# A change to a kernel

A Trainium2 kernel in Tile for eight cores. Each change is traced through the code before it is run; then its result is given, and at the end why.

## The inputs

From the reference program:

~~~python
D_MODEL = 1024
BATCH = 1
SEQ = 2048
DEPTH = 1
D_SSM = D_MODEL
SSM_HEAD_DIM = 64
SSM_HEADS = D_SSM // SSM_HEAD_DIM
SSM_GROUPS = 2
SSM_STATE = 128
CONV_WIDTH = 5
CHUNK = 128
D_XBC = D_SSM + 2 * SSM_GROUPS * SSM_STATE
ATTN_HEAD_DIM = 64
ATTN_HEADS = D_MODEL // ATTN_HEAD_DIM
ATTN_KV_HEADS = 4
D_ATTN = ATTN_HEADS * ATTN_HEAD_DIM
D_KV = ATTN_KV_HEADS * ATTN_HEAD_DIM
WINDOW = 128
BLOCK = 128
D_MIX = D_SSM + D_ATTN
D_FF = 4 * D_MODEL
EPS = 1e-6
IN_SIZES = (D_SSM, D_XBC, 2 * SSM_HEADS, D_ATTN, D_KV, D_KV)
D_IN = sum(IN_SIZES)
IN_OFFSETS = tuple(int(o) for o in np.cumsum(IN_SIZES)[:-1])
kernel_name = "hybrid_ssd_swa_encoder_layer"
_drawn_inputs = setup_float32
def setup_float32(seed: int = 0) -> dict:
    key = jax.random.key(0)
    ks = jax.random.split(key, 18)
    f32 = jnp.float32
    nrm = lambda k, shape, scale: jax.random.normal(k, shape, f32) * scale
    gain = lambda k, shape: 1.0 + 0.05 * jax.random.normal(k, shape, f32)
    dt0 = jnp.exp(jax.random.uniform(ks[5], (DEPTH, 2, SSM_HEADS), f32,
                                     jnp.log(1e-3), jnp.log(1e-1)))
    dt_bias = dt0 + jnp.log(-jnp.expm1(-dt0))
    a_log = jnp.log(jax.random.uniform(ks[6], (DEPTH, 2, SSM_HEADS), f32, 1.0, 16.0))
    return {
        "x": nrm(ks[0], (BATCH, SEQ, D_MODEL), 1.0),
        "norm_mix_pre": gain(ks[1], (DEPTH, D_MODEL)),
        "w_in": nrm(ks[2], (DEPTH, D_MODEL, D_IN), D_MODEL ** -0.5),
        "conv_w": nrm(ks[3], (DEPTH, CONV_WIDTH, D_XBC), CONV_WIDTH ** -0.5),
        "conv_b": nrm(ks[4], (DEPTH, D_XBC), 0.01),
        "dt_bias": dt_bias,
        "a_log": a_log,
        "d_skip": gain(ks[7], (DEPTH, SSM_HEADS)),
        "ssm_norm": gain(ks[8], (DEPTH, D_SSM)),
        "attn_sink": nrm(ks[9], (DEPTH, ATTN_HEADS), 0.5),
        "w_out": nrm(ks[10], (DEPTH, D_MIX, D_MODEL), D_MIX ** -0.5),
        "norm_mix_post": gain(ks[11], (DEPTH, D_MODEL)),
        "norm_mlp_pre": gain(ks[12], (DEPTH, D_MODEL)),
        "w_up": nrm(ks[13], (DEPTH, D_MODEL, D_FF), D_MODEL ** -0.5),
        "w_down": nrm(ks[14], (DEPTH, D_FF, D_MODEL), D_FF ** -0.5),
        "norm_mlp_post": gain(ks[15], (DEPTH, D_MODEL)),
    }
def setup_float32(seed=0):
    import zlib
    import numpy as np
    out = dict(_drawn_inputs(seed))
    spreads = {}
    factors = {'conv_b': 4.877, 'd_skip': 3.48, 'attn_sink': 8.0}
    for name, (base, spread) in spreads.items():
        noise = np.random.default_rng([zlib.crc32(name.encode()), seed]).standard_normal(out[name].shape)
        drawn = base * np.exp(spread * noise) if base else spread * noise
        out[name] = __import__('jax').numpy.asarray(drawn.astype(out[name].dtype))
    for name, factor in factors.items():
        out[name] = (out[name] * factor).astype(out[name].dtype)
    return out
def setup_inputs():
    return {k: jnp.asarray(v).astype(jnp.bfloat16) for k, v in setup_float32(0).items()}
~~~

## The kernel

This version passes the check below.

~~~python
import numpy as np
import ml_dtypes
import concourse.bass as bass
import concourse.tile as tile
from concourse import mybir
from concourse.libnrt import PhysicalAddress, get_dma_mask_from_physical, logical_to_physical_core_id
AF = mybir.ActivationFunctionType
OP = mybir.AluOpType
BF = mybir.dt.bfloat16
FH = mybir.dt.float16
F32 = mybir.dt.float32
EPS = 1e-6
D = 1024
NH = 16
def input_shard_spec():
    return {}
def _consts():
    i = np.arange(128)
    le = (i[:, None] <= i[None, :]).astype(np.float64)
    ge = (i[:, None] >= i[None, :]).astype(np.float64)
    lt = (i[:, None] < i[None, :]).astype(np.float64)
    gt = (i[:, None] > i[None, :]).astype(np.float64)
    cb = np.eye(128).astype(ml_dtypes.bfloat16)
    ch = np.concatenate([gt, lt, le, ge, np.ones((128, 128))], 1).astype(np.float16)
    q = i[:, None]
    k = np.arange(384)[None, :]
    dist = np.abs(k - 128 - q)
    pc = np.zeros((8, 128, 2, 384), np.float32)
    fl = np.ones((8, 128, 20), np.float32)
    for r in range(8):
        for c in range(2):
            key = (2 * r + c) * 128 + k - 128
            ok = (dist <= 128) & (key >= 0) & (key < 2048)
            pc[r, :, c] = np.where(ok, -dist, -(2.0 ** 30))
    for h in range(NH):
        slope = 2.0 ** (-8.0 * (h + 1) / NH)
        fl[:, (h % 2) * 64:(h % 2) * 64 + 64, 4 + h // 2] = 0.125 / slope
    fl[:, :, 12:] = -0.5
    fl[0, :, 0] = 0.0
    fl[7, :, 3] = 0.0
    return cb, ch, pc.astype(ml_dtypes.bfloat16), fl
def kernel(tc, ins, outs):
    nc = tc.nc
    V, S, G, T = nc.vector, nc.scalar, nc.gpsimd, nc.tensor
    cbn, chn, pcn, fln = _consts()
    cb_d = nc.inline_tensor(cbn, "c_bf")
    ch_d = nc.inline_tensor(chn, "c_fh")
    pc_d = nc.inline_tensor(pcn, "c_dist")
    fl_d = nc.inline_tensor(fln, "c_flag")
    from contextlib import ExitStack
    st = ExitStack()
    wp = st.enter_context(tc.tile_pool(name="w", bufs=6))
    cp = st.enter_context(tc.tile_pool(name="const", bufs=1))
    ps = st.enter_context(tc.psum_pool(name="ps", bufs=8))
    NB = {"pj": 2, "s": 2, "pt": 2, "sd": 2}
    def psum(tag, shape, dt=F32, name="ps"):
        return ps.tile(shape, dt, name=name, tag=tag, bufs=NB[tag])
    def flat(ap):
        return ap.rearrange("p a b -> p (a b)")
    p_small = st.enter_context(tc.tile_pool(name="small", bufs=4))
    p1c = ExitStack()
    p1 = p1c.enter_context(tc.tile_pool(name="p1", bufs=1))
    p1r = p1c.enter_context(tc.tile_pool(name="p1r", bufs=2))
    wi, wo, wu, wd = ins["w_in"][0], ins["w_out"][0], ins["w_up"][0], ins["w_down"][0]
    def w_load(src, n, name):
        k = src.shape[0] // 128
        t = wp.tile([128, k, n], BF, name=name, tag="w")
        nc.sync.dma_start(out=t[:], in_=src.rearrange("(c p) n -> p c n", p=128))
        return t
    hT = p1.tile([128, 8, 512], BF, name="hT")
    pid = nc.sync.partition_id()
    x = ins["x"]
    def k2tile(shape, name, dt=BF):
        return p1.tile(shape, dt, name=name, tag="k2", bufs=9)
    xt = [k2tile([128, D], f"x{j}") for j in range(4)]
    offs = [(pid * 256 + 1920) % 2048, pid * 256, pid * 256 + 128, (pid * 256 + 256) % 2048]
    vec = cp.tile([84, 128], BF, name="vec")
    nc.scalar.dma_start(out=vec[0:8, :], in_=ins["norm_mix_pre"][0].rearrange("(c p) -> c p", p=128))
    cb = cp.tile([128, 128], BF, name="cb")
    nc.scalar.dma_start(out=cb[:], in_=cb_d[:, :])
    nc.scalar.dma_start(out=vec[8:68, :], in_=ins["conv_w"][0].rearrange("t (c p) -> (t c) p", p=128))
    for j in (1, 2):
        nc.sync.dma_start(out=xt[j][:], in_=x[0, bass.ds(offs[j], 128), :])
    flag = cp.tile([128, 20], F32, name="flag")
    nc.sync.dma_start(out=flag[:], in_=fl_d[bass.ds(pid, 1)].rearrange("a p n -> p (a n)"))
    w_q = [w_load(wi[:, 2592:3104], 512, "w_q0")]
    for j in (0, 3):
        nc.sync.dma_start(out=xt[j][:], in_=x[0, bass.ds(offs[j], 128), :])
    w_dt = cp.tile([128, 8, 32], BF, name="w_dt")
    nc.sync.dma_start(out=w_dt[:], in_=wi[:, 2560:2592].rearrange("(c p) n -> p c n", p=128))
    w_bc = w_load(wi[:, 2048:2560], 512, "w_bc")
    ident = cb[:, 0:128]
    nhalf = flag[:, 12:20]
    nc.scalar.dma_start(out=vec[68:76, :], in_=ins["ssm_norm"][0].rearrange("(c p) -> c p", p=128))
    nc.scalar.dma_start(out=vec[76:84, :], in_=ins["norm_mlp_pre"][0].rearrange("(c p) -> c p", p=128))
    def bc_load(name, ap, n, dt=BF):
        t = cp.tile([128, n], dt, name=name)
        nc.sync.dma_start(out=t[:], in_=ap.partition_broadcast(128))
        return t
    dtb = bc_load("dtb", ins["dt_bias"][0].rearrange("a h -> (a h)"), 32)
    alg = bc_load("alg", ins["a_log"][0].rearrange("a h -> (a h)"), 32)
    ch = cp.tile([128, 640], FH, name="ch")
    nc.sync.dma_start(out=ch[:], in_=ch_d[:, :])
    gt_h, lt_h, le_h, ge_h, ones_h = (ch[:, 128 * i:128 * i + 128] for i in range(5))
    cbr = cp.tile([12, 128], BF, name="cbr")
    nc.sync.dma_start(out=cbr[:], in_=ins["conv_b"][0].rearrange("(c p) -> c p", p=128))
    dskb = cp.tile([128, 8], BF, name="dskb")
    for a in range(2):
        nc.sync.dma_start(out=dskb[64 * a:64 * a + 64, :], in_=ins["d_skip"][0].rearrange("(c a) -> a c", a=2)[a].partition_broadcast(64))
    w_q.append(w_load(wi[:, 3104:3616], 512, "w_q1"))
    w_kv = w_load(wi[:, 3616:4128], 512, "w_kv")
    dist = cp.tile([128, 2, 384], BF, name="dist")
    nc.sync.dma_start(out=dist[:], in_=pc_d[bass.ds(pid, 1)].rearrange("a p c n -> p (a c) n"))
    snk = bc_load("snk", ins["attn_sink"][0], NH)
    w_xs = [w_load(wi[:, 1024 + 512 * i:1536 + 512 * i], 512, f"w_xs{i}") for i in range(2)]
    w_z = [w_load(wi[:, 512 * i:512 * i + 512], 512, f"w_z{i}") for i in range(2)]
    w_o = [w_load(wo[512 * i:512 * i + 512, :], D, f"w_o{i}") for i in (2, 3, 0, 1)]
    vps = psum("sd", [128, 84], BF, "vps")
    T.transpose(vps[:], vec[:], ident[0:84, 0:84])
    vecT = cp.tile([128, 84], F32, name="vecT")
    V.tensor_copy(vecT[:], vps[:])
    nmix, nssm, nmlp = vecT[:, 0:8], vecT[:, 68:76], vecT[:, 76:84]
    cwh = cp.tile([128, 60], F32, name="cwh")
    V.tensor_scalar(cwh[:], vecT[:, 8:68], 0.5, None, op0=OP.mult)
    def rstd_of(ss, name, scale=1.0 / D, eps=EPS, n=1):
        v = p_small.tile([128, n], F32, name=name + "v", tag="rs_v")
        V.tensor_scalar(v[:], ss, scale, eps, op0=OP.mult, op1=OP.add)
        r = p_small.tile([128, n], F32, name=name + "r", tag="rs_r")
        G.tensor_tensor(r[:], v[:], nhalf[:, 0:n], op=OP.pow)
        return r
    hts = [k2tile([128, D], f"h{j}") for j in range(4)]
    for pair in ((1, 2), (0, 3)):
        for j in pair:
            ss = p_small.tile([128, 1], F32, name=f"ss{j}", tag="ss")
            junk = p1r.tile([128, D], BF, name=f"junk{j}", tag="r2", bufs=3)
            if j in (1, 0):
                S.activation(junk[:], xt[j][:], AF.Square, accum_out=ss[:])
            else:
                V.scalar_tensor_tensor(junk[:], xt[j][:], 1.0, xt[j][:], op0=OP.mult, op1=OP.mult, accum_out=ss[:])
            r = rstd_of(ss[:], f"rx{j}")
            if j in (0, 3):
                V.tensor_scalar(hts[j][:], xt[j][:], r[:], flag[:, j:j + 1], op0=OP.mult, op1=OP.mult)
            else:
                V.tensor_scalar(hts[j][:], xt[j][:], r[:], None, op0=OP.mult)
        for cc_ in range(2):
            tp_ = psum("s" if cc_ else "pt", [128, 4, 2, 128], BF, f"hps{pair[0]}{cc_}")
            for c4 in range(4):
                c = 4 * cc_ + c4
                for n, j in enumerate(pair):
                    T.transpose(tp_[:, c4, n, :], hts[j][:, 128 * c:128 * c + 128], ident)
                if pair[0] == 1:
                    dst, src = hT[:, c, 128:384], flat(tp_[:, c4])
                else:
                    dst, src = hT[:, c, :].rearrange("p (a b) -> p a b", b=128)[:, 0::3, :], tp_[:, c4]
                if c % 2 == 0:
                    V.tensor_scalar(dst, src, nmix[:, c:c + 1], None, op0=OP.mult)
                else:
                    S.activation(dst, src, AF.Copy, scale=nmix[:, c:c + 1])
    dps = psum("sd", [128, 2, 32], F32, "dps")
    for t in range(2):
        for c in range(8):
            T.matmul(dps[:, t, :], hT[:, c, 128 + 128 * t:256 + 128 * t], w_dt[:, c, :], start=c == 0, stop=c == 7)
    qT = p1.tile([128, 8, 256], BF, name="qT")
    def q_proj(i):
        pp = psum("pj", [128, 256], F32, f"qps{i}")
        for c in range(8):
            T.matmul(pp[:], w_q[i // 4][:, c, 128 * (i % 4):128 * (i % 4) + 128], hT[:, c, 128:384], start=c == 0, stop=c == 7)
        S.activation(qT[:, i, :], pp[:], AF.Copy, scale=flag[:, 4 + i:5 + i])
    for i in range(4):
        q_proj(i)
    u = p1.tile([128, 2, 32], F32, name="u")
    V.tensor_tensor(u[:], dps[:], dtb[:].unsqueeze(1).to_broadcast([128, 2, 32]), op=OP.add)
    au = p1.tile([128, 2, 32], F32, name="au")
    S.activation(au[:], u[:], AF.Abs)
    S.activation(au[:], au[:], AF.Exp, scale=-1.0)
    S.activation(au[:], au[:], AF.Ln, bias=1.0)
    dt = p1.tile([128, 2, 32], F32, name="dt")
    V.scalar_tensor_tensor(dt[:], u[:], 0.0, au[:], op0=OP.max, op1=OP.add)
    aexp = p1.tile([128, 32], F32, name="aexp")
    S.activation(aexp[:], alg[:], AF.Exp)
    dA0 = p1.tile([128, 2, 32], F32, name="dA0")
    V.scalar_tensor_tensor(dA0[:], dt[:], -1.0, aexp[:].unsqueeze(1).to_broadcast([128, 2, 32]), op0=OP.mult, op1=OP.mult)
    dA = p1.tile([128, 2, 32], FH, name="dA")
    V.tensor_scalar(dA[:], dA0[:], -60000.0, None, op0=OP.max)
    dAf = p1.tile([128, 2, 32], F32, name="dAf")
    V.tensor_copy(dAf[:], dA[:])
    nsnk = p1.tile([128, NH], F32, name="nsnk")
    V.tensor_scalar(nsnk[:], snk[:], -1.0, None, op0=OP.mult)
    dec = p1.tile([128, 2, 96], F32, name="dec")
    for c in range(2):
        eps_ = psum("sd", [128, 96], F32, f"eps{c}")
        T.matmul(eps_[:, 0:16], le_h, dA[:, c, 0:16], start=True, stop=True)
        T.matmul(eps_[:, 16:32], ge_h, dA[:, c, 16:32], start=True, stop=True)
        T.matmul(eps_[:, 32:48], gt_h, dA[:, c, 0:16], start=True, stop=True)
        T.matmul(eps_[:, 48:64], lt_h, dA[:, c, 16:32], start=True, stop=True)
        T.matmul(eps_[:, 64:96], ones_h, dA[:, c, :], start=True, stop=True)
        S.activation(dec[:, c, :], eps_[:], AF.Exp)
    wfb = p1.tile([128, 2, 32], F32, name="wfb")
    V.tensor_tensor(wfb[:], dec[:, :, 32:64], dt[:], op=OP.mult)
    mixT = cp.tile([128, 16, 256], BF, name="mixT")
    bcn = p1.tile([128, 4, 256], BF, name="bcn")
    xs = p1.tile([128, 8, 256], BF, name="xs")
    kT = p1.tile([128, 4, 512], BF, name="kT")
    vt = p1.tile([128, 4, 4, 65], BF, name="vt")
    def att_proj():
        for gp in range(2):
            pp = psum("pj", [128, 512], F32, f"kps{gp}")
            for c in range(8):
                T.matmul(pp[:], w_kv[:, c, 128 * gp:128 * gp + 128], hT[:, c, :], start=c == 0, stop=c == 7)
            V.tensor_copy(kT[0:64, 2 * gp, :], pp[0:64, :])
            V.tensor_copy(kT[64:128, 2 * gp + 1, :], pp[64:128, :])
            nc.scalar.dma_start(out=kT[64:128, 2 * gp, :], in_=kT[0:64, 2 * gp, :])
            nc.scalar.dma_start(out=kT[0:64, 2 * gp + 1, :], in_=kT[64:128, 2 * gp + 1, :])
        V.memset(vt[:, :, :, 64:65], 1.0)
        for j in range(4):
            pp = psum("pj", [128, 4, 64], F32, f"vps{j}")
            for c in range(8):
                T.matmul(flat(pp[:]), hT[:, c, 128 * j:128 * j + 128], w_kv[:, c, 256:512], start=c == 0, stop=c == 7)
            S.copy(vt[:, j, :, 0:64], pp[:])
        for i in range(4, 8):
            q_proj(i)
    class Att:
        def __init__(self, c, g):
            self.c, self.g = c, g
            self.sp = {}
        def score(self, j):
            c, g, h = self.c, self.g, 4 * self.g + j
            if j == 0:
                self.nm = p1r.tile([128, 4], F32, name=f"nm{c}{g}", tag="nm")
                self.P = p1r.tile([128, 4, 384], BF, name=f"P{c}{g}", tag="P", bufs=2)
            hs = slice(64 * (h % 2), 64 * (h % 2) + 64)
            self.sp[j] = psum("s", [128, 384], F32, f"sp{c}{h}")
            T.matmul(self.sp[j][:], qT[hs, h // 2, 128 * c:128 * c + 128], kT[hs, g, 128 * c:128 * c + 384], start=True, stop=True)
        def prob(self, j):
            c, g, h = self.c, self.g, 4 * self.g + j
            slope = 2.0 ** (-8.0 * (h + 1) / NH)
            sb = p1r.tile([128, 384], F32, name=f"sb{c}{h}", tag="sb", bufs=2)
            V.tensor_tensor_reduce(sb[:], self.sp[j][:], dist[:, c, :], -slope, nsnk[:, h:h + 1], OP.add, OP.min, self.nm[:, j:j + 1])
            S.activation(self.P[:, j, :], sb[:], AF.Exp, bias=self.nm[:, j:j + 1], scale=-1.0)
        def sink(self):
            c, g = self.c, self.g
            self.es = p1r.tile([128, 4], F32, name=f"es{c}{g}", tag="es")
            V.tensor_tensor(self.es[:], self.nm[:], snk[:, 4 * g:4 * g + 4], op=OP.add)
            S.activation(self.es[:], self.es[:], AF.Exp)
        def turn(self, jj, eng=None):
            c, g = self.c, self.g
            if jj == 0:
                self.PT = p1r.tile([128, 4, 3, 128], BF, name=f"PT{c}{g}", tag="PT", bufs=2)
            tp_ = psum("pt", [128, 2, 3, 128], BF, f"ptp{c}{g}{jj}")
            for j in range(2):
                for kb in range(3):
                    T.transpose(tp_[:, j, kb, :], self.P[:, 2 * jj + j, 128 * kb:128 * kb + 128], ident)
            o, i_ = self.PT[:, 2 * jj:2 * jj + 2].rearrange("p a b c -> p (a b c)"), tp_[:].rearrange("p a b c -> p (a b c)")
            if eng is None:
                eng = V if jj == 0 and g % 2 == 0 else S
            if eng is V:
                V.tensor_copy(o, i_)
            else:
                S.copy(o, i_)
        def av(self):
            c, g = self.c, self.g
            op_ = psum("pt", [128, 4, 65], F32, f"op{c}{g}")
            for j in range(4):
                for kb in range(3):
                    T.matmul(op_[:, j, :], self.PT[:, j, kb, :], vt[:, c + kb, g, :], start=kb == 0, stop=kb == 2)
            den = p1r.tile([128, 4], F32, name=f"den{c}{g}", tag="den")
            V.tensor_tensor(den[:], self.es[:], op_[:, :, 64], op=OP.add)
            V.reciprocal(den[:], den[:])
            self.ya = p1r.tile([128, 256], BF, name=f"ya{c}{g}", tag="ya")
            V.tensor_tensor(self.ya[:].rearrange("p (j d) -> p j d", j=4), op_[:, :, 0:64],
                            den[:].unsqueeze(2).to_broadcast([128, 4, 64]), op=OP.mult)
        def store(self):
            c, g = self.c, self.g
            yp = psum("pt", [128, 2, 128], BF, f"yap{c}{g}")
            for ct in range(2):
                T.transpose(yp[:, ct, :], self.ya[:, 128 * ct:128 * ct + 128], ident)
            S.copy(mixT[:, 8 + 2 * g:10 + 2 * g, 128 * c:128 * c + 128], yp[:])
    def attention(c, gs):
        for g in gs:
            at = Att(c, g)
            for j in range(4):
                at.score(j)
                at.prob(j)
            at.sink()
            at.turn(0)
            at.turn(1)
            at.av()
            at.store()
    diags = {}
    def diag_of(ct):
        dg = p1.tile([128, 5, 128], BF, name=f"diag{ct}", tag="diag", bufs=4)
        for tp in range(5):
            sc = cwh[:, tp * 12 + ct:tp * 12 + ct + 1]
            if tp == 4:
                S.activation(dg[:, tp, :], ident, AF.Copy, scale=sc)
            elif tp % 2 == 1:
                V.tensor_scalar(dg[:, tp, :], ident, sc, None, op0=OP.mult)
            else:
                G.tensor_scalar(dg[:, tp, :], ident, sc, 1.0, op0=OP.mult, op1=OP.mult)
        return dg
    def xbc(ct):
        if ct >= 8:
            w, o = w_bc, (ct - 8) * 128
        else:
            w, o = w_xs[ct // 4], (ct % 4) * 128
        dg = diag_of(ct)
        pp = psum("pj", [128, 260], F32, f"xbc{ct}")
        for c in range(8):
            T.matmul(pp[:], w[:, c, o:o + 128], hT[:, c, 126:386], start=c == 0, stop=c == 7)
        xb = p1r.tile([128, 260], BF, name=f"xb{ct}", tag="xb", bufs=3)
        if ct % 2 == 0:
            V.tensor_copy(xb[:], pp[:])
        else:
            S.copy(xb[:], pp[:])
        cps = psum("sd", [128, 256], F32, f"cps{ct}")
        for tp in range(5):
            T.matmul(cps[:], dg[:, tp, :], xb[:, tp:tp + 256], start=tp == 0, stop=False)
        T.matmul(cps[:], cbr[:], ident[0:12, ct:ct + 1].to_broadcast([12, 256]), start=False, stop=True)
        th = p1r.tile([128, 256], BF, name=f"th{ct}", tag="th", bufs=2)
        S.activation(th[:], cps[:], AF.Tanh)
        dst = bcn[:, ct - 8, :] if ct >= 8 else xs[:, ct, :]
        V.scalar_tensor_tensor(dst, th[:], 1.0, cps[:], op0=OP.add, op1=OP.mult)
    L = p1.tile([128, 2, 16, 128], BF, name="L")
    def decay_mats(c):
        for h0 in range(0, 16, 4):
            rf = p1r.tile([128, 4, 128], FH, name=f"rf{c}{h0}", tag="rf", bufs=2)
            rb = p1r.tile([128, 4, 128], FH, name=f"rb{c}{h0}", tag="rb", bufs=2)
            for j in range(4):
                sf, sb_ = dAf[:, c, h0 + j:h0 + j + 1], dAf[:, c, 16 + h0 + j:17 + h0 + j]
                V.tensor_scalar(rf[:, j, :], le_h, sf, None, op0=OP.mult)
                if j == 0:
                    V.tensor_scalar(rb[:, j, :], ge_h, sb_, None, op0=OP.mult)
                else:
                    G.tensor_scalar(rb[:, j, :], ge_h, sb_, 1.0, op0=OP.mult, op1=OP.mult)
            ep = psum("pt", [128, 4, 128], F32, f"ep{c}{h0}")
            T.matmul(flat(ep[:]), gt_h, flat(rf[:]), start=True, stop=False)
            T.matmul(flat(ep[:]), lt_h, flat(rb[:]), start=False, stop=True)
            S.activation(L[:, c, h0:h0 + 4, :], ep[:], AF.Exp)
    V.tensor_scalar(cbr[:], cbr[:], 0.5, None, op0=OP.mult)
    dskf = p1.tile([128, 8], F32, name="dskf")
    V.tensor_copy(dskf[:], dskb[:])
    snd = p1.tile([128, 8, 264], BF, name="snd", tag="snd")
    s0 = p1.tile([128, 2, 1024], BF, name="s0")
    sndv = snd[:, :, 0:256].rearrange("p r (d f) -> p r d f", d=2)
    CBm, Bt = [], []
    for ct in (8, 9, 10, 11):
        xbc(ct)
    att_proj()
    decay_mats(0)
    for c in range(2):
        sl = slice(128 * c, 128 * c + 128)
        btp = psum("sd", [128, 256], BF, f"btp{c}")
        for g in range(2):
            T.transpose(btp[:, 128 * g:128 * g + 128], bcn[:, g, sl], ident)
        bt = p1.tile([128, 256], BF, name=f"bt{c}")
        V.tensor_copy(bt[:], btp[:])
        Bt.append(bt)
        cbp = psum("sd", [128, 2, 128], F32, f"cbp{c}")
        for g in range(2):
            T.matmul(cbp[:, g, :], bcn[:, g, sl], bcn[:, 2 + g, sl], start=True, stop=True)
        cbm = p1.tile([128, 2, 2, 128], BF, name=f"cbm{c}")
        V.tensor_tensor(cbm[:, 0], cbp[:], le_h.unsqueeze(1).to_broadcast([128, 2, 128]), op=OP.mult)
        V.tensor_tensor(cbm[:, 1], cbp[:], ge_h.unsqueeze(1).to_broadcast([128, 2, 128]), op=OP.mult)
        CBm.append(cbm)
    X = [k2tile([128, NH, 64], f"X{c}") for c in range(2)]
    XW = [[k2tile([128, NH, 64], f"xw{d}{c}") for d in range(2)] for c in range(2)]
    XF = [[k2tile([128, NH, 64], f"x{d}{c}") for d in range(2)] for c in range(2)]
    def xmul(eng, out, c, g, coef):
        hh = slice(8 * g, 8 * g + 8)
        eng.tensor_tensor(out[:, hh, :], X[c][:, hh, :], coef[:, hh].unsqueeze(2).to_broadcast([128, 8, 64]), op=OP.mult)
    for g in range(2):
        xbc(4 * g)
        xbc(4 * g + 1)
        attention(0, [2 * g])
        xbc(4 * g + 2)
        xbc(4 * g + 3)
        attention(0, [2 * g + 1])
        if g == 0:
            decay_mats(1)
        tg = "sd" if g else "pt"
        for c in range(2):
            xp = psum(tg, [128, 512], BF, f"xp{c}{g}")
            for ct in range(4):
                T.transpose(xp[:, 128 * ct:128 * ct + 128], xs[:, 4 * g + ct, 128 * c:128 * c + 128], ident)
            S.copy(flat(X[c][:, 8 * g:8 * g + 8, :]), xp[:])
            xmul(V, XW[c][0], c, g, wfb[:, c, 0:16])
            xmul(G, XW[c][1], c, g, wfb[:, c, 16:32])
        for d in range(2):
            first, second = (0, 1) if d == 0 else (1, 0)
            fa = psum(tg, [128, 8, 64], F32, f"sa{d}{g}")
            T.matmul(flat(fa[:]), Bt[first][:, 128 * g:128 * g + 128], flat(XW[first][d][:, 8 * g:8 * g + 8, :]), start=True, stop=True)
            fb = psum(tg, [128, 8, 64], F32, f"sb{d}{g}")
            T.matmul(flat(fb[:]), Bt[second][:, 128 * g:128 * g + 128], flat(XW[second][d][:, 8 * g:8 * g + 8, :]), start=True, stop=True)
            S.copy(s0[:, d, 512 * g:512 * g + 512], flat(fa[:]))
            tm = p1r.tile([128, 8, 64], F32, name=f"stm{d}{g}", tag="pt", bufs=1)
            V.tensor_tensor(tm[:], fa[:],
                            dec[:, second, 64 + 16 * d + 8 * g:64 + 16 * d + 8 * g + 8].unsqueeze(2).to_broadcast([128, 8, 64]),
                            op=OP.mult)
            V.tensor_tensor(sndv[:, 4 * g:4 * g + 4, d, :], tm[:].rearrange("p (r a) b -> p r (a b)", a=2),
                            fb[:].rearrange("p (r a) b -> p r (a b)", a=2), op=OP.add)
    dprod = p1.tile([128, 2, 16], F32, name="dprod")
    V.tensor_tensor(flat(dprod[:]), dec[:, 0, 64:96], dec[:, 1, 64:96], op=OP.mult)
    dpv = dprod[:].rearrange("p d (r a) -> p r d a", a=2)
    dhi = snd[:, :, 256:260].rearrange("p r (d a) -> p r d a", d=2)
    V.tensor_copy(dhi, dpv)
    V.tensor_tensor(snd[:, :, 260:264].rearrange("p r (d a) -> p r d a", d=2), dpv, dhi, op=OP.subtract)
    for c in range(2):
        for d in range(2):
            for g in range(2):
                xmul(G, XF[c][d], c, g, dt[:, c, 16 * d:16 * d + 16])
    dskd = p1.tile([128, 8, 128], BF, name="dskd")
    for ct in range(8):
        S.activation(dskd[:, ct, :], ident, AF.Copy, scale=dskf[:, ct:ct + 1])
    rcv = p1.tile([128, 8, 264], BF, name="rcv")
    grp = [list(range(8))]
    with tc.collective(replica_groups=grp, shared_outs=[rcv[:]], sems=1) as cc:
        (sem,) = cc.sems
        cc.remote_dma_broadcast_einops(rcv[:], snd[:], remote_sem=sem, rearrange="R p S f -> S p R f")
        cc.wait_inc(sem, 16, acquire=[rcv[:]])
    ret = p1.tile([128, 8, 2, 2, 64], BF, name="ret", tag="snd")
    rv = rcv[:, :, 0:256].rearrange("p r (d a f) -> p r d a f", d=2, a=2)
    rdt = p1.tile([128, 8, 4], F32, name="rdt")
    rd = rdt[:].rearrange("p r (d a) -> p r d a", d=2)
    rcv2 = p1.tile([128, 8, 256], BF, name="rcv2")
    pv = rcv2[:].rearrange("p r (d f) -> p r d f", d=2)
    def scan():
        G.memset(ret[:, 0, 0], 0.0)
        G.memset(ret[:, 7, 1], 0.0)
        V.tensor_tensor(rdt[:], rcv[:, :, 256:260], rcv[:, :, 260:264], op=OP.add)
        for i in range(7):
            for d in range(2):
                r, to = (i, i + 1) if d == 0 else (7 - i, 6 - i)
                if i == 0:
                    V.tensor_copy(ret[:, to, d], rv[:, r, d])
                else:
                    for a in range(2):
                        V.scalar_tensor_tensor(ret[:, to, d, a], ret[:, r, d, a], rd[:, r, d, a:a + 1], rv[:, r, d, a],
                                               op0=OP.mult, op1=OP.add)
    def exchange_back():
        with tc.collective(replica_groups=grp, shared_outs=[rcv2[:]], sems=1) as cc:
            (sem,) = cc.sems
            cc.remote_dma_broadcast_einops(rcv2[:], ret[:].rearrange("p r d a f -> p r (d a f)"), remote_sem=sem,
                                           rearrange="R p S f -> S p R f")
            cc.wait_inc(sem, 16, acquire=[rcv2[:]])
    eoff = p1.tile([128, 2, 32], F32, name="eoff")
    for d in range(2):
        first, second = (0, 1) if d == 0 else (1, 0)
        dd = slice(16 * d, 16 * d + 16)
        V.tensor_copy(eoff[:, first, dd], dec[:, first, dd])
        V.tensor_tensor(eoff[:, second, dd], dec[:, second, dd], dec[:, first, 64 + 16 * d:80 + 16 * d], op=OP.mult)
    zg = [p1.tile([128, D], BF, name=f"zg{t}") for t in range(2)]
    zp = {}
    def gate_mm(t, i):
        zp[t, i] = psum("pj", [128, 512], F32, f"zps{t}{i}")
        for c in range(8):
            T.matmul(zp[t, i][:], hT[:, c, 128 + 128 * t:256 + 128 * t], w_z[i][:, c, :], start=c == 0, stop=c == 7)
        zp[t, i, "th"] = th = p1r.tile([128, 512], BF, name=f"zth{t}{i}", tag="yc", bufs=2)
        S.activation(th[:], zp[t, i][:], AF.Tanh, scale=0.5)
    def gate_mul(t, i):
        V.scalar_tensor_tensor(zg[t][:, 512 * i:512 * i + 512], zp[t, i, "th"][:], 1.0, zp[t, i][:], op0=OP.add, op1=OP.mult)
    ydiag, Ms, yz, sq = {}, {}, {}, {}
    def state_mm(c, g, d, state, tag="s"):
        op_ = psum(tag, [128, 8, 64], F32, f"yo{c}{g}{d}")
        T.matmul(flat(op_[:]), bcn[:, 2 + g, 128 * c:128 * c + 128], state, start=True, stop=True)
        return op_
    def state_scale(c, g, d, op_, decay):
        t = p1r.tile([128, 8, 64], BF, name=f"yt{c}{g}{d}", tag=f"yt{d}", bufs=2 - d)
        V.tensor_tensor(t[:], op_[:], decay[:, c, 16 * d + 8 * g:16 * d + 8 * g + 8].unsqueeze(2).to_broadcast([128, 8, 64]), op=OP.mult)
        return t
    def state_acc(c, g, t, last):
        T.matmul(flat(ydiag[c, g][:]), ident, flat(t[:]), start=False, stop=last)
    def decay_mul(c, g, eng):
        for q in range(2):
            h0 = 8 * g + 4 * q
            Mf = p1r.tile([128, 4, 128], BF, name=f"Mf{c}{h0}", tag="Mf", bufs=2)
            Mb = p1r.tile([128, 4, 128], BF, name=f"Mb{c}{h0}", tag="Mb", bufs=2)
            for d, M in ((0, Mf), (1, Mb)):
                eng.tensor_tensor(M[:], L[:, c, h0:h0 + 4, :], CBm[c][:, d, g, :].unsqueeze(1).to_broadcast([128, 4, 128]), op=OP.mult)
            Ms[c, g, q] = (Mf, Mb)
    def ssd_diag(c, g):
        sl = slice(128 * c, 128 * c + 128)
        yp = ydiag[c, g] = psum("sd", [128, 8, 64], F32, f"yp{c}{g}")
        for q in range(2):
            Mf, Mb = Ms[c, g, q]
            for j in range(4):
                h = 8 * g + 4 * q + j
                if j % 2 == 0:
                    T.matmul(flat(yp[:, 4 * q + j:4 * q + j + 2, :]), xs[:, h // 2, sl], dskd[:, h // 2, :], start=(q == 0 and j == 0), stop=False)
                T.matmul(yp[:, 4 * q + j, :], Mf[:, j, :], XF[c][0][:, h, :], start=False, stop=False)
                T.matmul(yp[:, 4 * q + j, :], Mb[:, j, :], XF[c][1][:, h, :], start=False, stop=False)
    def state_local(c, tag):
        d = 0 if c == 1 else 1
        ops = [state_mm(c, g, d, s0[:, d, 512 * g:512 * g + 512], tag) for g in range(2)]
        for g in range(2):
            state_acc(c, g, state_scale(c, g, d, ops[g], dec), False)
    def gated(c, g):
        if g == 0:
            sq[c] = p_small.tile([128, 2], F32, name=f"yss2{c}", tag="ss2")
            yz[c] = p1r.tile([128, NH, 64], BF, name=f"yz{c}", tag="r2", bufs=3)
        hh = slice(8 * g, 8 * g + 8)
        V.tensor_tensor(yz[c][:, hh, :], ydiag[c, g][:], zg[c][:].rearrange("p (h d) -> p h d", d=64)[:, hh, :], op=OP.mult)
        junk = p1r.tile([128, 512], BF, name=f"yjunk{c}{g}", tag="yc", bufs=2)
        S.activation(junk[:], flat(yz[c][:, hh, :]), AF.Square, accum_out=sq[c][:, g:g + 1])
    def ssd_off(c, fill):
        o = [state_mm(c, 0, d, pv[:, 0:4, d, :]) for d in range(2)]
        t = [state_scale(c, 0, d, o[d], eoff) for d in range(2)]
        fill(2)
        state_acc(c, 0, t[0], False)
        o = [state_mm(c, 1, 0, pv[:, 4:8, 0, :])]
        state_acc(c, 0, t[1], True)
        o.append(state_mm(c, 1, 1, pv[:, 4:8, 1, :]))
        t = [state_scale(c, 1, 0, o[0], eoff)]
        gated(c, 0)
        t.append(state_scale(c, 1, 1, o[1], eoff))
        fill(2)
        state_acc(c, 1, t[0], False)
        fill(3)
        state_acc(c, 1, t[1], True)
        gated(c, 1)
    def ssd_rstd(c):
        ss = p_small.tile([128, 1], F32, name=f"yss{c}", tag="ss")
        V.tensor_tensor(ss[:], sq[c][:, 0:1], sq[c][:, 1:2], op=OP.add)
        return rstd_of(ss[:], f"ry{c}", scale=1.0 / D, eps=4 * EPS)
    def ssd_norm(c, r, tag):
        sl = slice(128 * c, 128 * c + 128)
        yn = p1r.tile([128, D], BF, name=f"yn{c}", tag="r2", bufs=3)
        V.tensor_scalar(yn[:], flat(yz[c][:]), r[:], None, op0=OP.mult)
        yp2 = psum(tag, [128, 8, 128], BF, f"ysp{c}")
        for ct in range(8):
            T.transpose(yp2[:, ct, :], yn[:, 128 * ct:128 * ct + 128], ident)
        V.tensor_tensor(mixT[:, 0:4, sl], yp2[:, 0:4], nssm[:, 0:4].unsqueeze(2).to_broadcast([128, 4, 128]), op=OP.mult)
        for ct in range(4, 8):
            S.activation(mixT[:, ct, sl], yp2[:, ct, :], AF.Copy, scale=nssm[:, ct:ct + 1])
    x1 = [cp.tile([128, D], F32, name=f"x1_{t}") for t in range(2)]
    h2T = cp.tile([128, 8, 256], BF, name="h2T")
    def post_a(t, halves, wb, nm):
        ss2 = p_small.tile([128, 2], F32, name=f"{nm}ss{t}", tag="ss2")
        pws = []
        for i in range(2):
            jk = cp.tile([128, 512], BF, name=f"{nm}jk{t}{i}", tag="h2")
            S.activation(jk[:], halves[i][:], AF.Square, accum_out=ss2[:, i:i + 1])
            pw = cp.tile([128, 512], F32, name=f"{nm}pw{t}{i}", tag="pw", bufs=2)
            V.tensor_tensor(pw[:], halves[i][:], wb[:, 512 * i:512 * i + 512], op=OP.mult)
            pws.append(pw)
        ss = p_small.tile([128, 1], F32, name=f"{nm}s{t}", tag="ss")
        V.tensor_tensor(ss[:], ss2[:, 0:1], ss2[:, 1:2], op=OP.add)
        return pws, rstd_of(ss[:], f"{nm}r{t}")
    def post_b(pr, resid, out_t):
        pws, r = pr
        for i in range(2):
            s = slice(512 * i, 512 * i + 512)
            V.scalar_tensor_tensor(out_t[:, s], pws[i][:], r[:], resid[:, s], op0=OP.mult, op1=OP.add)
    def post(t, halves, wb, resid, out_t, nm):
        post_b(post_a(t, halves, wb, nm), resid, out_t)
    mx = {}
    def mix_part(t, n, i):
        if t not in mx:
            mx[t] = [psum("pj", [128, 512], F32, f"mx{t}{i_}") for i_ in range(2)]
        T.matmul(mx[t][i][:], mixT[:, (n + 8) % 16, 128 * t:128 * t + 128], w_o[n // 4][:, n % 4, 512 * i:512 * i + 512], start=n == 0, stop=n == 15)
    def h2_rstd(t):
        ss2 = p_small.tile([128, 2], F32, name=f"h2ss{t}", tag="ss2")
        for i in range(2):
            jk = cp.tile([128, 512], BF, name=f"h2jk{t}{i}", tag="h2")
            S.activation(jk[:], x1[t][:, 512 * i:512 * i + 512], AF.Square, accum_out=ss2[:, i:i + 1])
        ss = p_small.tile([128, 1], F32, name=f"h2s{t}", tag="ss")
        V.tensor_tensor(ss[:], ss2[:, 0:1], ss2[:, 1:2], op=OP.add)
        return rstd_of(ss[:], f"h2r{t}")
    def h2_out(t, r):
        tk = slice(128 * t, 128 * t + 128)
        h2 = cp.tile([128, D], BF, name=f"h2_{t}", tag="h2")
        V.tensor_scalar(h2[:, 0:512], x1[t][:, 0:512], r[:], None, op0=OP.mult)
        S.activation(h2[:, 512:1024], x1[t][:, 512:1024], AF.Copy, scale=r[:])
        for i in range(2):
            hp = psum("pt", [128, 4, 128], BF, f"h2p{t}{i}")
            for ct in range(4):
                T.transpose(hp[:, ct, :], h2[:, 512 * i + 128 * ct:512 * i + 128 * ct + 128], ident)
            if i == 0:
                V.tensor_tensor(h2T[:, 0:4, tk], hp[:], nmlp[:, 0:4].unsqueeze(2).to_broadcast([128, 4, 128]), op=OP.mult)
            else:
                for ct in range(4):
                    S.activation(h2T[:, 4 + ct, tk], hp[:, ct, :], AF.Copy, scale=nmlp[:, 4 + ct:5 + ct])
    wpost = k2tile([128, D], "wpost")
    nc.sync.dma_start(out=wpost[:], in_=ins["norm_mix_post"][0].partition_broadcast(128))
    xres = [None, k2tile([128, D], "xr1"), k2tile([128, D], "xr2")]
    for j in (1, 2):
        nc.sync.dma_start(out=xres[j][:], in_=x[0, bass.ds(offs[j], 128), :])
    fillers = []
    def fill(n):
        for _ in range(min(n, len(fillers))):
            fillers.pop(0)()
    def mix_fill(t, ns):
        fillers.extend((lambda n=n, i=i: mix_part(t, n, i)) for i in range(2) for n in ns)
    ET = mybir.EngineType
    with tc.manual_schedule(engines={ET.PE, ET.DVE, ET.Activation}):
        at = [Att(1, g) for g in range(4)]
        at[0].score(0)
        at[0].score(1)
        at[0].prob(0)
        at[0].prob(1)
        gate_mm(0, 0)
        at[0].score(2)
        at[0].score(3)
        at[0].prob(2)
        at[0].prob(3)
        at[0].sink()
        gate_mul(0, 0)
        gate_mm(0, 1)
        at[0].turn(0)
        at[0].turn(1, S)
        decay_mul(0, 1, V)
        gate_mul(0, 1)
        ssd_diag(0, 1)
        at[0].av()
        at[1].score(0)
        at[1].score(1)
        decay_mul(0, 0, G)
        scan()
        exchange_back()
        gate_mm(1, 0)
        at[0].store()
        gate_mm(1, 1)
        ssd_diag(0, 0)
        at[1].prob(0)
        at[1].prob(1)
        at[1].score(2)
        at[1].score(3)
        gate_mul(1, 0)
        gate_mul(1, 1)
        at[1].prob(2)
        at[1].prob(3)
        at[1].sink()
        state_local(0, "pt")
        mix_fill(0, range(8))
        fill(2)
        at[1].turn(0, S)
        fill(2)
        at[1].turn(1, S)
        fill(2)
        ssd_off(0, fill)
        at[1].av()
        r = ssd_rstd(0)
        at[2].score(0)
        at[2].score(1)
        at[2].prob(0)
        at[2].prob(1)
        at[1].store()
        at[2].score(2)
        ssd_norm(0, r, "pt")
        fill(99)
        at[2].score(3)
        at[2].prob(2)
        at[2].prob(3)
        at[2].sink()
        decay_mul(1, 0, G)
        mix_fill(0, range(8, 16))
        fill(4)
        at[3].score(0)
        at[3].score(1)
        at[2].turn(0, S)
        at[3].prob(0)
        fill(3)
        at[2].turn(1, S)
        at[3].prob(1)
        fill(3)
        at[3].score(2)
        at[3].score(3)
        at[2].av()
        at[3].prob(2)
        at[3].prob(3)
        at[3].sink()
        fill(99)
        at[2].store()
        pr = post_a(0, mx[0], wpost, "mx")
        ssd_diag(1, 0)
        decay_mul(1, 1, V)
        at[3].turn(0, S)
        at[3].turn(1, S)
        post_b(pr, xres[1], x1[0])
        ssd_diag(1, 1)
        at[3].av()
        r2 = h2_rstd(0)
        state_local(1, "s")
        at[3].store()
        mix_fill(1, range(8))
        ssd_off(1, fill)
        r = ssd_rstd(1)
        h2_out(0, r2)
        fill(99)
        ssd_norm(1, r, "s")
        mix_fill(1, range(8, 16))
        fill(99)
        post(1, mx[1], wpost, xres[2], x1[1], "mx")
        h2_out(1, h2_rstd(1))
    p1c.close()
    p2 = st.enter_context(tc.tile_pool(name="p2", bufs=1, reuse_waits="tile"))
    fT = p2.tile([128, 32, 256], BF, name="fT")
    w_u = [w_load(wu[:, 512 * i:512 * i + 512], 512, f"w_u{i}") for i in range(8)]
    w_d = []
    for i in range(8):
        t = p2.tile([128, 4, D], BF, name=f"w_d{i}")
        nc.sync.dma_start(out=t[:], in_=wd[512 * i:512 * i + 512, :].rearrange("(c p) n -> p c n", p=128))
        w_d.append(t)
    wmlp = p2.tile([128, D], BF, name="wmlp")
    nc.sync.dma_start(out=wmlp[:], in_=ins["norm_mlp_post"][0].partition_broadcast(128))
    def up(f, tk, n):
        pp = psum(("sd", "s")[f % 2], [128, 2, n], F32, f"up{f}_{tk.start}")
        for a in range(2):
            ff = 2 * f + a
            for c in range(8):
                T.matmul(pp[:, a, :], w_u[ff // 4][:, c, 128 * (ff % 4):128 * (ff % 4) + 128], h2T[:, c, tk], start=c == 0, stop=c == 7)
        rl = p2.tile([128, 2, n], F32, name=f"rl{f}_{tk.start}", tag="rl", bufs=3)
        S.activation(rl[:], pp[:], AF.Relu)
        V.tensor_tensor(fT[:, 2 * f:2 * f + 2, tk], rl[:], pp[:], op=OP.mult)
    NS = 8
    for tk in (slice(0, 128), slice(128, 256)):
        for f in range(NS):
            up(f, tk, 128)
    for f in range(NS, 16):
        up(f, slice(0, 256), 256)
    dst = outs[0][0].rearrange("(r t p) f -> t p r f", r=8, t=2)
    every = [p2.tile([128, 7, D], BF, name=f"every{t}") for t in range(2)]
    for t in range(2):
        for r in range(7):
            V.memset(every[t][:, r, :], 0.0)
    def gather(cc, t, yo):
        for arm in tc.SwitchCoreId([mybir.EngineType.Pool], n=256):
            rank = arm.logical % 8
            def phys(r):
                return logical_to_physical_core_id(arm.logical - rank + r, arm.node_id_4)
            if rank == 0:
                cc.wait_entry_barrier(synchronizes=[every[t][:]])
                total = sum(bin(get_dma_mask_from_physical(phys(r), phys(0))).count("1") for r in range(1, 8))
                for i in range(2):
                    cc.wait_inc(cc.sems[2 * t + i], total, acquire=[every[t][:, :, 512 * i:512 * i + 512]])
            else:
                pa = PhysicalAddress.from_phys(phys(0), node_id=arm.node_id_4)
                for i in range(2):
                    s = slice(512 * i, 512 * i + 512)
                    cc.remote_dma(every[t][:, rank - 1, s], yo[:, s], remote_sem=cc.sems[2 * t + i], pid=pa.pnc, routing_id=pa.rid,
                                  dma_engine_mask=get_dma_mask_from_physical(phys(rank), phys(0)))
    with tc.collective(replica_groups=grp, shared_outs=[every[0][:], every[1][:]], sems=4) as cc:
        for t in range(2):
            tk = slice(128 * t, 128 * t + 128)
            halves = []
            for i in range(2):
                pp = psum("pj" if t == 0 else "pt", [128, 512], F32, f"dn{t}{i}")
                for k in range(32):
                    T.matmul(pp[:], fT[:, k, tk], w_d[k // 4][:, k % 4, 512 * i:512 * i + 512], start=k == 0, stop=k == 31)
                halves.append(pp)
            yo = p2.tile([128, D], BF, name=f"yo{t}", tag="yo")
            post(t, halves, wmlp, x1[t], yo, "dn")
            nc.scalar.dma_start(out=dst[t, :, 0, :], in_=yo[:])
            gather(cc, t, yo)
            for i in range(2):
                s = slice(512 * i, 512 * i + 512)
                nc.sync.dma_start(out=dst[t, :, 1:8, s], in_=every[t][:, :, s])
    st.close()
~~~

## The check

Each version is built for the chip and then run in the instruction-level simulator with its race detector on. The run must end, and the outputs must be finite and agree with the reference within bounds. A version can fail by a data race, a semaphore race, a deadlock, NaN or inf, wrong values, a read of memory that it has not written, or a refusal by the build. The simulator fills memory that was never written with NaN and refuses most reads of bytes that still belong to an earlier tile. Tile gives a tile its slot at its first write; tiles of one tag take their slots in the order in which the code first writes them, while other ready work may be reordered; a deadlock over slots is found when the kernel is built.

## Change 1, to the kernel above

~~~diff
--- before.py
+++ after.py
@@ -62,10 +62,13 @@
     p1 = p1c.enter_context(tc.tile_pool(name="p1", bufs=1))
     p1r = p1c.enter_context(tc.tile_pool(name="p1r", bufs=2))
     wi, wo, wu, wd = ins["w_in"][0], ins["w_out"][0], ins["w_up"][0], ins["w_down"][0]
-    def w_load(src, n, name):
+    def w_load(src, n, name, after=None):
         k = src.shape[0] // 128
         t = wp.tile([128, k, n], BF, name=name, tag="w")
-        nc.sync.dma_start(out=t[:], in_=src.rearrange("(c p) n -> p c n", p=128))
+        dm = nc.sync.dma_start(out=t[:], in_=src.rearrange("(c p) n -> p c n", p=128))
+        if after is not None:
+            tc.add_manual_dep(dm.ins, after.ins.name, mybir.DependencyInfo(mybir.DependencyClass.Sync, mybir.DependencyReason.DATA),
+                              reason="weights behind the state exchange")
         return t
     hT = p1.tile([128, 8, 512], BF, name="hT")
     pid = nc.sync.partition_id()
@@ -458,10 +461,11 @@
         S.activation(th[:], zp[t, i][:], AF.Tanh, scale=0.5)
     def gate_mul(t, i):
         V.scalar_tensor_tensor(zg[t][:, 512 * i:512 * i + 512], zp[t, i, "th"][:], 1.0, zp[t, i][:], op0=OP.add, op1=OP.mult)
-    ydiag, Ms, yz, sq = {}, {}, {}, {}
+    ydiag, Ms, yz, sq, off_mm = {}, {}, {}, {}, {}
     def state_mm(c, g, d, state, tag="s"):
         op_ = psum(tag, [128, 8, 64], F32, f"yo{c}{g}{d}")
-        T.matmul(flat(op_[:]), bcn[:, 2 + g, 128 * c:128 * c + 128], state, start=True, stop=True)
+        op_mm = T.matmul(flat(op_[:]), bcn[:, 2 + g, 128 * c:128 * c + 128], state, start=True, stop=True)
+        off_mm[c, g, d, tag] = op_mm
         return op_
     def state_scale(c, g, d, op_, decay):
         t = p1r.tile([128, 8, 64], BF, name=f"yt{c}{g}{d}", tag=f"yt{d}", bufs=2 - d)
@@ -488,11 +492,11 @@
                     T.matmul(flat(yp[:, 4 * q + j:4 * q + j + 2, :]), xs[:, h // 2, sl], dskd[:, h // 2, :], start=(q == 0 and j == 0), stop=False)
                 T.matmul(yp[:, 4 * q + j, :], Mf[:, j, :], XF[c][0][:, h, :], start=False, stop=False)
                 T.matmul(yp[:, 4 * q + j, :], Mb[:, j, :], XF[c][1][:, h, :], start=False, stop=False)
-    def state_local(c, tag):
+    def local_mm(c, g, tag):
         d = 0 if c == 1 else 1
-        ops = [state_mm(c, g, d, s0[:, d, 512 * g:512 * g + 512], tag) for g in range(2)]
-        for g in range(2):
-            state_acc(c, g, state_scale(c, g, d, ops[g], dec), False)
+        return state_mm(c, g, d, s0[:, d, 512 * g:512 * g + 512], tag)
+    def local_add(c, g, op_):
+        state_acc(c, g, state_scale(c, g, 0 if c == 1 else 1, op_, dec), False)
     def gated(c, g):
         if g == 0:
             sq[c] = p_small.tile([128, 2], F32, name=f"yss2{c}", tag="ss2")
@@ -605,12 +609,14 @@
         at[0].sink()
         gate_mul(0, 0)
         gate_mm(0, 1)
+        decay_mul(0, 1, V)
         at[0].turn(0)
         at[0].turn(1, S)
-        decay_mul(0, 1, V)
         gate_mul(0, 1)
         ssd_diag(0, 1)
+        o1 = local_mm(0, 1, "s")
         at[0].av()
+        local_add(0, 1, o1)
         at[1].score(0)
         at[1].score(1)
         decay_mul(0, 0, G)
@@ -620,71 +626,76 @@
         at[0].store()
         gate_mm(1, 1)
         ssd_diag(0, 0)
+        o0 = local_mm(0, 0, "pt")
+        local_add(0, 0, o0)
         at[1].prob(0)
         at[1].prob(1)
+        gate_mul(1, 0)
+        mix_fill(0, range(8))
+        fill(1)
+        ssd_off(0, fill)
+        gate_mul(1, 1)
+        r = ssd_rstd(0)
         at[1].score(2)
         at[1].score(3)
-        gate_mul(1, 0)
-        gate_mul(1, 1)
         at[1].prob(2)
         at[1].prob(3)
+        fill(3)
+        ssd_norm(0, r, "pt")
         at[1].sink()
-        state_local(0, "pt")
-        mix_fill(0, range(8))
-        fill(2)
         at[1].turn(0, S)
-        fill(2)
+        fill(99)
         at[1].turn(1, S)
-        fill(2)
-        ssd_off(0, fill)
-        at[1].av()
-        r = ssd_rstd(0)
+        mix_fill(0, range(8, 16))
         at[2].score(0)
         at[2].score(1)
         at[2].prob(0)
         at[2].prob(1)
-        at[1].store()
+        fill(4)
+        at[1].av()
         at[2].score(2)
-        ssd_norm(0, r, "pt")
-        fill(99)
+        fill(2)
         at[2].score(3)
         at[2].prob(2)
+        fill(2)
+        at[1].store()
         at[2].prob(3)
         at[2].sink()
         decay_mul(1, 0, G)
-        mix_fill(0, range(8, 16))
-        fill(4)
+        fill(2)
         at[3].score(0)
-        at[3].score(1)
         at[2].turn(0, S)
         at[3].prob(0)
-        fill(3)
+        fill(2)
+        at[3].score(1)
+        at[3].prob(1)
         at[2].turn(1, S)
-        at[3].prob(1)
-        fill(3)
+        fill(2)
         at[3].score(2)
+        at[3].prob(2)
+        fill(99)
+        at[2].av()
         at[3].score(3)
-        at[2].av()
-        at[3].prob(2)
         at[3].prob(3)
         at[3].sink()
-        fill(99)
+        pr = post_a(0, mx[0], wpost, "mx")
         at[2].store()
-        pr = post_a(0, mx[0], wpost, "mx")
         ssd_diag(1, 0)
+        at[3].turn(0, S)
         decay_mul(1, 1, V)
-        at[3].turn(0, S)
         at[3].turn(1, S)
         post_b(pr, xres[1], x1[0])
+        o = [local_mm(1, g, "s") for g in range(2)]
         ssd_diag(1, 1)
         at[3].av()
+        local_add(1, 0, o[0])
+        local_add(1, 1, o[1])
         r2 = h2_rstd(0)
-        state_local(1, "s")
         at[3].store()
         mix_fill(1, range(8))
         ssd_off(1, fill)
+        h2_out(0, r2)
         r = ssd_rstd(1)
-        h2_out(0, r2)
         fill(99)
         ssd_norm(1, r, "s")
         mix_fill(1, range(8, 16))
@@ -694,7 +705,7 @@
     p1c.close()
     p2 = st.enter_context(tc.tile_pool(name="p2", bufs=1, reuse_waits="tile"))
     fT = p2.tile([128, 32, 256], BF, name="fT")
-    w_u = [w_load(wu[:, 512 * i:512 * i + 512], 512, f"w_u{i}") for i in range(8)]
+    w_u = [w_load(wu[:, 512 * i:512 * i + 512], 512, f"w_u{i}", off_mm[0, 0, 1, "s"] if i == 0 else None) for i in range(8)]
     w_d = []
     for i in range(8):
         t = p2.tile([128, 4, D], BF, name=f"w_d{i}")
~~~

### Trace

1. The hunks in order.
- `w_load` gains `after`; given one, it adds a Sync edge from the load to that instruction.
- `off_mm` records the matmul of each `state_mm` under `(c, g, d, tag)`.
- `state_local` is split into `local_mm` (one PSUM tile) and `local_add` (tag `yt{d}`, then `ydiag[c, g]`).
- The schedule: `decay_mul(0, 1, V)` precedes `at[0].turn(0)`. The local state terms are spread out, with (0,1) in tag `s`, (0,0) in `pt`, and both of chunk 1 in `s`. `ssd_off(0, fill)` comes before `at[1].score(2)` and before `gate_mul(1, 1)`. The fills are recounted, `post_a(0)` precedes `at[2].store()`, and `h2_out(0, r2)` precedes `ssd_rstd(1)`.
- `w_u0` is loaded with `off_mm[0, 0, 1, "s"]` as `after`; the other seven get None.

2. The key. `off_mm[0, 0, 1, "s"]` needs a call `state_mm(0, 0, 1, ..., "s")`. The first line of `ssd_off(0)` is `[state_mm(c, 0, d, pv[:, 0:4, d, :]) for d in range(2)]` with the default tag `s`, so d=1 makes the entry. `local_mm(0, 0, "pt")` makes `(0,0,1,"pt")`, a different key. `local_mm(0, 1, "s")` makes `(0,1,1,"s")`, later overwritten by `ssd_off` and never read. The lookup succeeds.

3. Can the added edge close a cycle? The load is traced after the whole manual block, and it depends on a matmul inside that block. That matmul needs `rcv2`, `bcn` and an `s` bank, none of which comes from a weight loaded at `w_u0` or later. The loads the block needs (`w_z`, `wpost`, `xr1`, `xr2` and `w_o` among them) are traced earlier. Tag `w` has six slots; after `w_z0`, `w_z1` and four `w_o`, `w_u0` needs a slot released by an earlier weight, such as `w_z0` after `gate_mm(1, 0)`. The edge only makes the load later and removes no data wait. Argument order puts the waiting instruction first and the name of the awaited one second. No cycle.

4. Tag `pj`, two banks, is the tightest place. `gate_mm(1, 0)` and `gate_mm(1, 1)` leave `zps10` and `zps11` in both banks. `gate_mul(1, 0)` frees the first, but `gate_mul(1, 1)` now comes after `ssd_off(0, fill)` on V. Question: does PE reach `mx[0][1]` inside `ssd_off`, waiting for a bank that V frees only after `ssd_off`?
The fillers run `for i in range(2) for n in ns`, so entries 1 to 8 are i=0, n=0..7. `fill(1)` takes n=0. Inside `ssd_off`, `fill(2)`, `fill(2)`, `fill(3)` take n=1..7. The total is 8, all on `mx[0][0]`. Entry 9, the first write of `mx[0][1]`, comes in the later `fill(3)`, after `gate_mul(1, 1)` has been placed on V. `psum()` creates both tiles at `fill(1)`, but a slot is taken only at first write. One filler more would have closed a cycle: PE waits for V's `gate_mul(1, 1)`, V for `gated(0, 1)`, and that for PE's last `state_acc`. With eight it closes without one.

5. The remaining fill counts. The first sixteen are 8, then 3, then `fill(99)` takes 5, so the list is empty before `mix_fill(0, range(8, 16))`. The second sixteen are 4+2+2+2+2+2=14, and `fill(99)` takes 2 before `post_a(0)`. Each bank sees n=0 first with start and n=15 last with stop. n=0..7 reads `mixT` 8..15 of token block 0, stored by `attention(0, ...)`. n=8..15 reads `mixT` 0..7, written by `ssd_norm(0, r, "pt")`, which precedes that second `mix_fill`. For block 1, `at[0]` through `at[3]` have all stored before `mix_fill(1, range(8))`. `mx[1]` takes `pj` after `post_a(0)` has read both halves.

6. Tag `yc`, two slots: `zth10` and `zth11` hold both. `yjunk00` takes the slot freed by `gate_mul(1, 0)`. `yjunk01` can reuse `yjunk00`, whose only access is one Square. If it instead waited for `zth11`, ScalarE would wait for V's `gate_mul(1, 1)`, which needs only `zth11` and `zps11`; V's preceding multiply in `gated(0, 1)` does not wait for that Square. Either way it proceeds.

7. Tag `s`, two banks. `at[0]` prob 2 and 3 free theirs before `local_mm(0, 1, "s")`. PE then runs `av`, whose V work precedes the scale in `local_add`; after it, `state_acc`, `score(0)`, `score(1)`. V reaches the scale without needing those scores.
`at[1].prob(0)` and `prob(1)` free both banks before `ssd_off(0)` takes two. Inside it, `yo010` and `yo011` follow the scales of the first pair. `score(2)` and `score(3)` come after, and the scales that free their banks sit earlier on V.
For `at[3]` each score has an earlier prob to free a bank. `o` then takes both banks; `ssd_diag(1, 1)` uses `sd` and `at[3].av()` uses `pt`. The two `local_add` free them before `ssd_off(1)`. Closed.

8. Tag `pt`. `yo001` from `local_mm(0, 0, "pt")` follows `op10` and `yap10`, freed by the `ya` multiply and the store copy; it is freed by its own scale at once. `ysp0`, the `at[1]` turns, `op11`, `yap11` and `h2p` each have their reader before two further tiles are asked for.

9. Tag `yt1` has one slot. `local_add(0, 1)`, `local_add(0, 0)` and `ssd_off(0)` write it in turn, each write after a `state_acc` already placed on PE. In `ssd_off`, `state_acc(c, 0, t[1], True)` precedes the V scale that rewrites `yt1`. Tag `yt0` has two, used by chunk 1's local terms the same way.

10. Accumulation. `ssd_diag` opens `ydiag[c, g]` with start only at q=0, j=0; every `local_add` comes after the `ssd_diag` of the same key, for (0,1), (0,0), (1,0) and (1,1). The Trainium skill's PSUM page says a first matmul clears the bits of its whole bank on the quadrants it writes, so a second start there while the group is still open would be fatal. Each full-bank tile has its own slot, and the `local_mm` starts fall in `s` or `pt`. The sums have the same terms. The `sd` banks of `ydiag[0, *]` are freed by `gated(0, *)` well before `ssd_diag(1, *)`.

11. The attention buffers. `P` (2): `P12` replaces `P10`, already turned; `P13` replaces `P11`, turned before `at[3].prob(0)`. `es13` needs `es11`, read by `at[1].av()` earlier. `PT12` needs `PT10`, read by `at[0].av()`; `PT13` needs `PT11`, read by `at[1].av()`. `ya12` needs `ya10`, stored early. `nm12` and `nm13` follow the matching sinks.

12. Decay and tail. `decay_mul(0, 1, V)` reads `L` and `CBm`, both written before the block; `ssd_diag(0, 1)` still follows. `decay_mul(1, 1, V)` waits for `ssd_diag(1, 0)`, which is earlier on PE. `h2_out(0, r2)` uses `r2`, not the later `r`. Tag `h2` has one slot, and its earlier users are ScalarE Squares already placed.

13. The exchange. `ssd_off(0)` reads `pv` soon after `exchange_back()`; `acquire=[rcv2[:]]` orders the read. `scan()` needs only V and G work placed ahead of that point, so no core's send waits on its own `ssd_off`.

14. Weighing. The riskiest new access is the first write of `mx[0][1]` against `zps11`; it is closed by the count of eight fillers ahead of `gate_mul(1, 1)`. Every other moved block finds its bank or slot released earlier on the fixed engine orders. The forecast is a pass; the remaining doubt lies in how the builder places the manual edge.

Verdict before the run: it passes the check (chance of passing: 85 in 100).

### Result

The version passed the check.

## Why change 1 passed

A near version deadlocked:

~~~text
concourse.bass_interp.DeadlockException: Deadlock detected!
Tile mx01_1539 (needed by I-1572, InstMatmult from kernel.py::563) is waiting for a slot of tag 'pj' of pool 'ps' (bufs=2); all of that tag's slots are held by mx00_1538, zps11_1494.
Tile w_u2_2058 (needed by I-2059, InstDMACopy from kernel.py::68) is waiting for a slot of tag 'w' of pool 'w' (bufs=6); all of that tag's slots are held by w_o0_169, w_o1_171, w_o2_165, w_o3_167, w_u0_2054, w_u1_2056.
If the tiles on a line above must be live at the same time, raise bufs= for their tag or give some of them another tag.
[cut]
~~~

From that version to this one:

~~~diff
--- before.py
+++ after.py
@@ -633,5 +633,5 @@
         gate_mul(1, 0)
         mix_fill(0, range(8))
-        fill(4)
+        fill(1)
         ssd_off(0, fill)
         gate_mul(1, 1)
~~~

The tightest place is tag `pj`, which has two banks. When `ssd_off(0, fill)` runs, one bank belongs to `mx00` and the other to `zps11`. The only reader left for `zps11` is `gate_mul(1, 1)`, which follows `ssd_off` in the fixed order of the vector engine.

`mix_fill(0, range(8))` queues eight entries for `mx[0][0]`, then eight for `mx[0][1]`. With `fill(1)` before and `fill(2)`, `fill(2)`, `fill(3)` inside, exactly eight are drawn, all on `mx00`. The first write of `mx01` falls in the later `fill(3)`, after `gate_mul(1, 1)`.

The near version has `fill(4)`, so eleven entries are drawn by the end of `ssd_off`. The ninth, inside its last `fill(3)`, first writes `mx01`. The message names that tile waiting for `pj`, held by `mx00_1538` and `zps11_1494`. The tensor engine then stands before `state_acc(c, 1, t[1], True)`; the vector engine needs that result in `gated(c, 1)` before it can reach `gate_mul(1, 1)`.

The rule is stated under the check, and the message agrees with it: a tile takes its slot at its first write. The release of the old holder keeps its place in the manual order. The `w_u2` line is likely a consequence, since `w_o` tiles stay held while the mix matmuls cannot proceed.

The trace in hindsight. The forecast was right. Step 4 decided it: it drew eight fillers, placed the ninth after `gate_mul(1, 1)`, and named the cycle that one more would close; the near version shows that cycle. The recount agrees: 1+2+2+3 = 8, then 3+5 empties the first sixteen, and 14+2 the second. Step 13 says too much with "needs only V and G work": `scan()` also reads `rcv`, so it waits for the peers' first broadcast, which was sent before the manual block. The result settles the placement doubt left in step 14 for this build. Step 5's token-block ordering and step 10's bank accumulation agree with the pass in the simulator; a chip was not run.

To carry over. When fillers are recounted in a manual schedule, count to the entry that first writes the next tile of a full PSUM tag, and check that the last reader of the old holder comes earlier on its engine.
